# A change to a kernel

A Trainium2 kernel in raw Bass. Each change is traced through the code before it is run; then its result is given, and at the end why.

## The inputs

From the reference program:

~~~python
D_MODEL = 1024
BATCH = 1
SEQ = 256
DEPTH = 1
PLE_DIM = 256
HEAD_DIM = 64
A_Q_HEADS = 8
A_KV_HEADS = 2
A_GROUP = A_Q_HEADS // A_KV_HEADS
A_WINDOW = 128
B_HEADS = 8
B_PATTERNS = ((128, 1), (512, 4), (2048, 16))
N_HEADS_TOTAL = A_Q_HEADS + B_HEADS
A_Q = A_Q_HEADS * HEAD_DIM
A_KV = A_KV_HEADS * HEAD_DIM
B_W = B_HEADS * HEAD_DIM
D_IN = A_Q + 2 * A_KV + 3 * B_W
D_MIX = A_Q + B_W
D_FF = 2816
NUM_BUCKETS = 32
MAX_DISTANCE = 2048
BLOCK = 128
EPS = 1e-6
NEG_INF = -1e30
DEPTH_2 = 2
CTX_LEN = 256
GRID_W = 64
N_HEADS = 8
N_KV_HEADS = 2
KV_GROUP = N_HEADS // N_KV_HEADS
HEAD_DIM_2 = 128
ATTN_WIDTH = N_HEADS * HEAD_DIM_2
KV_WIDTH = N_KV_HEADS * HEAD_DIM_2
ROPE_AXIS_DIM = HEAD_DIM_2 // 2
ROPE_THETA = 10000.0
Q_BLOCK = 128
HYENA_WIDTH = D_MODEL // 2
HYENA_PROJ = 3 * HYENA_WIDTH
SHORT_CONV = 3
FILTER_EMB = 33
FILTER_BANDS = (FILTER_EMB - 1) // 2
FILTER_HIDDEN = 64
FILTER_OUT_GAIN = 0.05
DECAY_TARGET = 1e-2
FAST_DECAY_PCT = 0.3
SLOW_DECAY_PCT = 1.5
def setup_inputs(seed=0):
    out = dict(first_inputs(seed))
    for name, value in second_inputs(seed + 1).items():
        if name != "x":
            out[name + "_2"] = value
    return out
def setup_inputs(seed=0):
    import zlib
    import numpy as np
    out = dict(_drawn_inputs(seed))
    spreads = {}
    factors = {'sinks': 8.0,
     'ffn2_post_g': 3.675,
     'ple_pre_g': 4.846,
     'ctx_2': 3.844,
     'b_mod_2': 4.042,
     'q_norm_2': 8.0,
     'k_norm_2': 8.0,
     'conv_b_2': 8.0,
     'filt_freq_2': 3.848}
    for name, (base, spread) in spreads.items():
        noise = np.random.default_rng([zlib.crc32(name.encode()), seed]).standard_normal(out[name].shape)
        drawn = base * np.exp(spread * noise) if base else spread * noise
        out[name] = jnp.asarray(drawn.astype(out[name].dtype))
    for name, factor in factors.items():
        out[name] = (out[name] * factor).astype(out[name].dtype)
    return out
~~~

## The kernel

This version passes the check below. Parts that the changes do not touch are left out, as marked.

~~~python
from contextlib import ExitStack
import numpy as np
import concourse.bass as bass
from concourse import mybir
F32 = mybir.dt.float32
F32R = mybir.dt.float32r
ALU = mybir.AluOpType
ACT = mybir.ActivationFunctionType
AX = mybir.AxisListType
P = 128
D = 1024
KT = D // P
TX = 256
TB = 2 * TX
DFF = 2816
FT = DFF // P
EPS = 1e-6
CH = 2048
RING = 3
AHEAD = 2
# ... lines 21 to 57 left out
    col = np.tile(np.arange(64, dtype=np.float32), TX // 64)
# ... lines 59 to 63 left out
    lin = np.linspace(0.0, 1.0, TX, dtype=np.float32)[:, None]
# ... lines 65 to 90 left out
    at, used = {}, []
# ... lines 92 to 107 left out
FIRST, TOTAL = {}, 0
for _name, _n in STAGES:
    FIRST[_name] = TOTAL
# ... lines 111 to 114 left out
OUT_BANK = ((4, 7), (5, 0))
# ... lines 116 to 125 stand in the diff
FILTER_LOADS = 16 * 11
SWAP = [p ^ 1 for p in range(32)]
HY_FIRST = (("hy", 4), ("hy", 6), ("hy", 8), ("hy", 10))
# ... lines 129 to 135 stand in the diff
X_SHARED = (3, 5, 7)
# ... lines 137 to 146 left out
LATER_RING = 4
# ... lines 148 to 169 left out
def lin(i, step, const):
    return const if i is None else i * step + const
# ... lines 172 to 185 left out
def two_blocks_kernel(nc, d):
    with ExitStack() as ctx:
        sems = {}
        def S(name):
            if name not in sems:
                sems[name] = ctx.enter_context(nc.semaphore(name))
            return sems[name]
        K = 1024
# ... lines 194 to 196 left out
        def at(name, shape, off, dt=F32):
            assert off + 4 * int(np.prod(shape[1:])) <= slab, name
            return nc.alloc_sbuf_tensor_at(name, shape, dt, offset=base + off)
        X = at("X", [P, KT, TB], 0)
# ... lines 201 to 206 left out
        AHI2, ALO2 = AHL2[:, 0, :, :], AHL2[:, 1, :, :]
# ... lines 208 to 219 left out
        A = 144 * K
# ... lines 221 to 226 left out
        LRAW = [at(f"LRAW{n}", [P, 4, TX], off * K) for n, off in enumerate((120, 124, 128, 188))]
        LACC = [at(f"LACC{n}", [P, 4, TX], off * K) for n, off in enumerate((132, 136, 140, 176, 180, 184))]
        MROW1 = at("MROW1", [P, 512], 200 * K)
        SQ1, SQ2 = at("SQ1", [P, KT, TX], A), at("SQ2", [P, KT, TB], A)
# ... lines 231 to 251 left out
        FWS = [at("FWS0", [P, 2, HW], A + 44 * K), at("FWS1", [P, 2, HW], 136 * K)]
        HBR = [at("HBR0", [1, HW], 138 * K), at("HBR1", [1, HW], 140 * K)]
        ZF = [at("ZF0", [FH + FE, P], A + 31 * K), at("ZF1", [FH + FE, P], 136 * K)]
        FW = [[at(f"FW{l}{i}", [P, FH], off + 256 * i) for i in range(3)] for l, off in enumerate((129 * K, 137 * K))]
# ... lines 256 to 261 stand in the diff
        A2HI, A2LO = at("A2HI", [P, KT, TB], A + 16 * K, F32R), at("A2LO", [P, KT, TB], A + 32 * K, F32R)
        MG = at("MG", [P, KT, TB], A)
        YF, OUTS = at("YF", [P, KT, TX], A + 16 * K), at("OUTS", [P, 2, D], A + 24 * K)
        GU = at("GU", [P, RING, 2, TX], 192 * K)
        SIL = at("SIL", [P, RING, TB], 192 * K)
# ... lines 267 to 269 left out
        RT = at("RT", [P, TB], 200 * K)
        QROOT = RT[:, TX:TX + P]
        ODD = at("ODD", [P, 2, P], 200 * K)
        PAR = at("PAR", [P, 4, P], 202 * K)
# ... lines 274 to 281 left out
        MOD = sm("MOD", [P, 2, 48, 2])
        GM = sm("GM", [P, 2, 2, 8, 2])
        HG = sm("HG", [P, 2, 8])
        SC = sm("SC", [P, 4 + 8 * 32])
        STD, RC = sm("STD", [P, 32]), sm("RC", [P, 32])
        NM, SMX, RS = sm("NM", [P, 2, 8]), sm("SMX", [P, 2, 8]), sm("RS", [P, 2, 8])
# ... lines 288 to 290 left out
        PS = ctx.enter_context(nc.psum_tensor("PS", [P, 8, 512], F32))
# ... lines 292 to 298 left out
        def over_tiles(ap, n):
            return ap.unsqueeze(1).broadcast_to([P, n, ap.shape[1]])
# ... lines 301 to 319 left out
            return [ring2(j, n)[:, t, :] for t in range(2)]
# ... lines 321 to 326 stand in the diff
            before = max(c for c in range(q) if WIN_BANK[c] == WIN_BANK[q])
# ... lines 328 to 343 left out
        def acc_ready(eng, stage, inst, m, n):
# ... lines 345 to 348 left out
            else:
                eng.wait_ge(S("pe_done"), FIRST[stage] + FT // 2)
        def stat_row(n_norm, t):
            return PS[:, STAT_BANK[n_norm], 0:P * t]
        def rms_row(n_norm):
            return RT[:, 0:TX] if n_norm in COPIED else PS[:, ROW_BANK[n_norm], 0:TX]
        def grouped(n_norm, t):
# ... lines 356 to 362 stand in the diff
                eng.wait_ge(S("mod_used"), MAIN)
            else:
                eng.wait_ge(S("pe_done"), FIRST["mix0"])
# ... lines 366 to 387 left out
        def _(sp):
            def load(i, c, src, dst, half=lambda ap, t: ap[:, t * (ap.shape[1] // 2):(t + 1) * (ap.shape[1] // 2), :]):
                if c >= RING:
                    sp.wait_ge(S("lo_done"), lin(i, 3, split_parts(c - RING)))
                if c < HALVED:
                    for part, sem in enumerate((f"raw{c}", f"raw_end{c}")):
                        ks = slice(KT // 2 * part, KT // 2 * part + KT // 2)
# ... lines 395 to 399 left out
            def cols(w, n_first, k=KT, width=2 * P):
# ... lines 401 to 531 left out
        def _(pool):
# ... lines 533 to 556 left out
            def tap_weights(layer):
                pool.wait_ge(S(("filter", "late")[layer]), FILTER_LOADS)
                for r, op in enumerate((ALU.add, ALU.subtract)):
                    pool.tensor_tensor(FWS[layer][:, r, :], FW4[layer][:, 0:HW], FW4[layer][:, HW:2 * HW], op).then_inc(S("f_w"), 1)
            def x_update(u, ks=range(KT)):
# ... lines 562 to 567 stand in the diff
                    pool.tensor_tensor(SQ2[:, k, TX:TB], X[:, k, TX:TB], RT[:, TX:TB], ALU.mult).then_inc(S("xrc"), 1)
# ... lines 569 to 571 left out
            for h in range(2):
                pool.dma_start(KS[64 - 64 * h:128 - 64 * h, :], Z[64 * h:64 * h + 64, 4, :]).then_inc(S("ks"), 16)
# ... lines 574 to 580 left out
            x_update(2)
# ... lines 582 to 587 stand in the diff
                    front = HY[:, 8:12, TX * g:TX * g + P]
                    back = HY[:, 8:12, TX * g + P:TX * g + TX][:, :, ::-1]
                    for r, op in enumerate((ALU.add, ALU.subtract)):
# ... lines 591 to 608 left out
        def _(act):
            def split_w(i, c):
                if c >= TOTAL:
                    return
                act.wait_ge(S(f"raw{c % RING}"), lin(i, 32, 32 * (c // RING + 1)))
                if c >= RING:
                    act.wait_ge(S("pe_done"), lin(i, 3, c - RING + 1))
                act.activation(WHI[:, c % RING, :], RAW[:, c % RING, :], ACT.Copy).then_inc(S("hi_done"), 1)
# ... lines 617 to 644 left out
            def norm_std(n_norm, t):
                act.wait_ge(S("n_ss"), n_norm + 1)
                if n_norm in ROW_BANK:
                    act.activation(grouped(n_norm, t), PS[:, STAT_BANK[n_norm], 0:32 * t], ACT.Sqrt, scale=1.0 / D, bias=EPSC[:, 0:1])\
                       .then_inc(S("n_std"), 1)
                else:
                    act.activation(RT[:, 0:P * t], stat_row(n_norm, t), ACT.Sqrt, scale=1.0 / D, bias=EPSC[:, 0:1])\
                       .then_inc(S("n_std"), 1)
# ... lines 653 to 655 left out
            def context_row(n_norm):
                act.wait_ge(S("n_bcc"), CTX_DONE[n_norm])
                act.activation(RT[:, TX:TB], PS[:, CTX_BANK[n_norm], 0:TX], ACT.Copy).then_inc(S("n_rtc"), 1)
# ... lines 659 to 816 left out
            def mod_tile(first, k, v):
                return MOD[:, layer, first + k, v:v + 1]
# ... lines 819 to 824 left out
            def modulated(n_norm, inst, which, shift, t, ready, squared=0):
                n = P * t
                squares(lambda k: X[:, k, 0:n], lambda k: SQ2[:, k, 0:n], ready, range(squared, KT))
                norm_std(n_norm, t)
                for k in range(KT):
                    act.wait_ge(S("xm"), KT * inst + k + 1)
                    act.activation(AHI2[:, k, 0:TX], SQ2[:, k, 0:TX], ACT.Identity, bias=mod_tile(shift, k, 0))\
                       .then_inc(S("act_hi"), 1)
                    if t == 4 and k == 1:
                        context_row(n_norm)
                if t == 4 and layer == 0:
                    ctx_modulated(inst, which, shift)
            def ctx_modulated(inst, which, shift, ks=range(KT)):
                for k in ks:
                    act.wait_ge(S("xrc"), KT * inst + k + 1)
                    act.activation(SQ2[:, k, TX:TB], SQ2[:, k, TX:TB], ACT.Identity,
                                   scale=GM[:, layer, which, k, 1:2], bias=mod_tile(shift, k, 1)).then_inc(S("xmc"), 1)
# ... lines 842 to 847 stand in the diff
            for layer in range(2):
                nt = TB if layer == 0 else TX
                y_done = 4 if layer == 0 else 6
                if layer == 0:
# ... lines 852 to 858 stand in the diff
                    act.wait_ge(S("h_ss"), 6 * layer + pair + 1)
                    act.wait_ge(S("qkv_ev"), 6 * layer + pair + 2)
                    q2 = QKV[:, 2 * pair:2 * pair + 2, 0:nt]
                    act.activation(HSQ[:, :, 0:nt], q2, ACT.Square).then_inc(S("h_sq"), 1)
                    act.activation(q2, q2, ACT.Identity, scale=par("q_norm_2", layer)).then_inc(S("h_gain"), 1)
# ... lines 864 to 872 stand in the diff
                    act.wait_ge(S("y_tr"), sum(GROUPS[:layer]) + g + 1)
                    act.activation(VTT[g][:, :, :], PS[:, 4:6, :], ACT.Copy).then_inc(S("y_vt"), 1)
                def odd_part(y):
                    act.wait_ge(S("y_inv"), 4 * layer + y + 1)
                    act.activation(ODD[:, :, :], PS[:, 6, TX:TB].rearrange("p (m n) -> p m n", m=2), ACT.Copy).then_inc(S("y_odd"), 1)
# ... lines 878 to 881 left out
                def gated_hi():
                    act.wait_ge(S("y_h"), y_done)
                    for m in range(HT):
                        act.activation(HHI[:, m, 0:nt], HY[:, 8 + m, 0:nt], ACT.Copy).then_inc(S("hh_hi"), 1)
# ... lines 886 to 911 left out
                def exps(u):
# ... lines 913 to 915 left out
                    for t in range(2):
                        src = PS[:, 2 * s + t, :] if grp == 0 else PS[:, 2 * s, TX * t:TX * t + TX]
                        n = TB if grp == 0 else TX
                        col = h * tq + 2 * grp + t
                        act.activation(PB[:, s, t, 0:n], src, ACT.Exp, scale=RC[:, col:col + 1],
                                       bias=NM[:, s, t:t + 1], accum_out=SMX[:, s, t:t + 1]).then_inc(S("b_ex"), 1)
                for q, (kind, m0) in enumerate(WIN[layer]):
                    c = FIRST[f"win{layer}"] + q
# ... lines 924 to 930 stand in the diff
                        spectrum_out(0, 2)
# ... lines 932 to 951 left out
                    act.wait_ge(S("pe_done"), c + 1)
                    if kind == "hy":
                        hyena_tiles(q, m0)
                    else:
                        act.activation(QKV[:, m0:m0 + 2, 0:win_n(layer, q)], win_out(layer, q), ACT.Copy).then_inc(S("qkv_ev"), 1)
                    if q == KEYS[layer]:
                        act.wait_ge(S("qkv_ev"), 6 * layer + 1)
                        act.activation(key_squares(layer), QKV[:, 8:10, :].rearrange("p a (b n) -> p (a b) n", n=TX), ACT.Square)\
                           .then_inc(S("h_sq"), 1)
# ... lines 961 to 967 stand in the diff
                    if u % 2 == 0 and u and u // 2 + 2 < len(units) // 2:
# ... lines 969 to 1030 left out
                if layer == 1:
                    act.activation(A2HI[:, :, TX:WIDE], MOD[:, 1, 24:32, 0:1].broadcast_to([P, KT, 2]), ACT.Copy).then_inc(S("act_hi"), 1)
# ... lines 1033 to 1035 left out
                if layer == 1:
# ... lines 1037 to 1041 left out
                        out_squares([k])
# ... lines 1043 to 1049 stand in the diff
                else:
                    modulated(9, 1, 1, 24, t, updated, 4)
                inst = 2 + layer
                def silus2(i, j, c):
# ... lines 1054 to 1062 left out
                    act.wait_ge(S("pe_done"), lin(i, 3, c + 1))
                    if j >= RING:
                        act.wait_ge(S("h"), lin(i, 3, FT * inst + j - RING + 1))
# ... lines 1066 to 1077 stand in the diff
                            spectrum_out(1, ct)
# ... lines 1079 to 1081 left out
            squares(lambda k: X[:, k, 0:TX], lambda k: SQ1[:, k, :], lambda k: act.wait_ge(S("xd"), 2 * KT + k + 1))
            act.wait_ge(S("n_ss"), 13)
            act.activation(STD[:, 0:2], PS[:, 6, 0:2], ACT.Sqrt, scale=1.0 / D, bias=EPSC[:, 0:1]).then_inc(S("n_std"), 1)
# ... lines 1085 to 1090 left out
        def _(dve):
            def split_w(i, c):
                if c >= TOTAL:
                    return
                dve.wait_ge(S("hi_done"), lin(i, 3, split_parts(c)))
                dve.tensor_tensor(WLO[:, c % RING, :], RAW[:, c % RING, :], WHI[:, c % RING, :].bitcast(F32), ALU.subtract)\
                   .then_inc(S("lo_done"), 1)
# ... lines 1098 to 1109 left out
            def mod_sums(rows, layer, r):
                g, row, _ = PAR_AT["b_mod_2"]
                bias = PAR[:, g, row + 48 * layer:row + 48 * layer + 48].rearrange("p (r b c) -> p r b c", r=3, b=4)
# ... lines 1113 to 1123 left out
            def later_sums(j):
                for i in range(3 * (j - LATER_AT), 3 * (j - LATER_AT) + 3):
# ... lines 1126 to 1131 left out
                    for v, a in enumerate(later_accs(i)):
                        raw, col = LRAW[i % LATER_RING][:, :, :], SC[:, 4 + 32 * k + v:4 + 32 * k + v + 1]
# ... lines 1134 to 1189 left out
            def norm_row(n_norm, t, between=None):
                dve.wait_ge(S("n_std"), n_norm + 1)
                if n_norm in ROW_BANK:
                    dve.reciprocal(grouped_half(n_norm, 0), grouped_half(n_norm, 0)).then_inc(S("n_rt"), 1)
                    if t == 4:
                        dve.reciprocal(grouped_half(n_norm, 1), grouped_half(n_norm, 1)).then_inc(S("n_rt2"), 1)
                    if between:
                        between()
                    dve.wait_ge(S("n_bc"), ROWS_DONE[n_norm])
                    if n_norm in COPIED:
                        dve.tensor_copy(RT[:, 0:TX], PS[:, ROW_BANK[n_norm], 0:TX]).then_inc(S("n_copy"), 1)
                        dve.wait_ge(S("n_copy"), COPIED.index(n_norm) + 1)
                    return
                dve.reciprocal(RT[:, 0:P * t], RT[:, 0:P * t]).then_inc(S("n_rt"), 1)
                dve.wait_ge(S("n_rt"), n_norm + 1)
# ... lines 1205 to 1275 left out
                    dve.tensor_tensor(GU[:, j % RING, :, :], ringw(j)[:, :, 0:TX], GU[:, j % RING, :, :], ALU.add).then_inc(S("gu_sum"), 1)
# ... lines 1277 to 1429 left out
            def modulated(n_norm, inst, a_inst, which, shift, t, extra=0, between=None):
                halves = t // 2
                norm_row(n_norm, t, between)
                def low(k):
                    dve.wait_ge(S("act_hi"), KT * a_inst + extra + k + 1)
                    dve.scalar_tensor_tensor(out=ALO2[:, k, 0:TX], in0=SQ2[:, k, 0:TX], scalar=MOD[:, layer, shift + k, 0:1],
                                             in1=AHI2[:, k, 0:TX].bitcast(F32), op0=ALU.add, op1=ALU.subtract)\
                       .then_inc(S("act_lo"), 1)
                for k in range(KT):
                    dve.scalar_tensor_tensor(out=SQ2[:, k, 0:TX], in0=X[:, k, 0:TX], scalar=GM[:, layer, which, k, 0:1],
                                             in1=rms_row(n_norm), op0=ALU.mult, op1=ALU.mult).then_inc(S("xm"), 1)
                    if k >= 2:
                        low(k - 2)
                low(KT - 2)
# ... lines 1444 to 1457 stand in the diff
                def keys():
                    dve.wait_ge(S("h_krow"), layer + 1)
                    for kv in range(2):
                        dve.scalar_tensor_tensor(out=QKV[:, 8 + kv, :], in0=QKV[:, 8 + kv, :], scalar=par("k_norm_2", layer),
                                                 in1=key_bank(layer, kv), op0=ALU.mult, op1=ALU.mult).then_inc(S("h_kn"), 1)
                def turned_round(r):
# ... lines 1464 to 1471 left out
                    dve.tensor_tensor(BR[:, :, :], BR[:, :, :], over_tiles(ROPE[:, 1, :], 2), ALU.mult).then_inc(S("h_sin"), 1)
# ... lines 1473 to 1481 left out
# ... lines 1482 to 1490 stand in the diff
                        dve.wait_ge(S("hy_taps"), turn + 1)
                        dve.scalar_tensor_tensor(out=y3[:, :, 0:TX - 1], in0=u3[:, :, 1:TX],
                                                 scalar=par("conv_w_2", 36 * layer + 24 + m), in1=y3[:, :, 0:TX - 1],
                                                 op0=ALU.mult, op1=ALU.add).then_inc(S("hy_taps"), 1)
                        if m >= 8:
                            dve.wait_ge(S("hy_taps"), turn + 2)
                            dve.tensor_tensor(HY[:, m, 0:nt], HY[:, m, 0:nt], HY[:, m - 4, 0:nt], ALU.mult).then_inc(S("hy_v"), 1)
# ... lines 1498 to 1552 left out
                def maxima(u):
# ... lines 1554 to 1559 left out
                    col = h * tq + 2 * grp
                    dve.tensor_tensor(NM[:, s, 0:2], NM[:, s, 2:4], RC[:, col:col + 2], ALU.mult).then_inc(S("b_nm"), 1)
# ... lines 1562 to 1570 left out
                def attended(u):
                    grp, h = units[u]
# ... lines 1573 to 1579 stand in the diff
                            key_roots()
                        elif q == 6:
# ... lines 1582 to 1595 left out
                        elif q == 10:
                            turned_round(2)
                            keys_lo()
                            summed(2)
# ... lines 1600 to 1606 stand in the diff
                            spectra(1)
                            key_roots()
                        elif q == 8:
# ... lines 1610 to 1698 left out
                def gated_update(src, m, gate, sem):
                    for v in range(nt // TX):
                        g = slice(TX * v, TX * v + TX)
                        dve.scalar_tensor_tensor(out=X[:, m, g], in0=src[:, g], scalar=MOD[:, layer, gate + m, v:v + 1],
# ... lines 1703 to 1713 stand in the diff
                for j in range(4):
                    c = FIRST[f"out{layer}"] + j
                    split_w(None, c + AHEAD)
                    for t in range(2):
                        if j == 3 and t == 0:
                            dve.wait_ge(S("out_half"), layer + 1)
                        else:
                            dve.wait_ge(S("pe_done"), c + 1)
# ... lines 1722 to 1725 left out
                dve.wait_ge(S("xo"), xo_now)
# ... lines 1727 to 1733 stand in the diff
                    dve.tensor_copy(STD[:, 16 + 2 * j:18 + 2 * j], ringw(j)[:, :, TX])
                    dve.tensor_tensor(SIL[:, j, :].rearrange("p (t n) -> p t n", t=2), ringw(j)[:, :, 0:TX], over_tiles(RT[:, 0:TX], 2), ALU.mult)\
                       .then_inc(S("gu_sum"), 1)
# ... lines 1737 to 1739 left out
                    dve.scalar_tensor_tensor(out=HB2[:, j, 0:TX], in0=SIL[:, j, TX:TB], scalar=STD[:, 17 + 2 * j:18 + 2 * j],
                                             in1=SIL[:, j, 0:TX], op0=ALU.add, op1=ALU.mult).then_inc(S("h"), 1)
                def hidden2(i, j, c):
# ... lines 1743 to 1748 left out
                    if layer == 1 and i is None and j < UNNORMED:
                        unnormed(j)
# ... lines 1751 to 1757 stand in the diff
                    other = ring2(j, nt)[:, 1:2, :] if layer == 0 else SIL[:, j % RING:j % RING + 1, TX:TB]
                    dve.tensor_tensor(HB2[:, bass.ds(lin(i, 3, j), 1), 0:nt], SIL[:, j % RING:j % RING + 1, 0:nt], other, ALU.mult)\
# ... lines 1760 to 1765 left out
                    later_columns()
# ... lines 1767 to 1781 stand in the diff
            dve.wait_ge(S("out_tr"), 2)
            for a in range(2):
                dve.tensor_scalar(OUTS[:, 0, 512 * a:512 * a + 512], PS[:, OUT_BANK[0][a], :], STD[:, 2:3], None, ALU.mult)\
                   .then_inc(S("out_ev0"), 1)
        @block.tensor
        def _(pe):
# ... lines 1788 to 1796 left out
            def by_columns(i, c, outs, hi, lo, n, k_tiles=KT, width=2 * P, ready=None, between=None):
                chunk_ready(i, c)
                if ready:
                    one_bank = n == TX and len(outs) == 2
                    for k in range(k_tiles):
                        ready(k)
                        for t, out in enumerate(outs):
                            last = product(out, *weights(c, t, k, width), hi[:, k, 0:n], lo[:, k, 0:n],
                                           k == 0 and not (one_bank and t), k == k_tiles - 1, shared=True)
                    last.then_inc(S("pe_done"), 1)
                    return
                for t, out in enumerate(outs):
                    for k in range(k_tiles):
                        last = product(out, *weights(c, t, k, width), hi[:, k, 0:n], lo[:, k, 0:n], k == 0, k == k_tiles - 1)
                    if between and t == 0:
                        between(last)
                last.then_inc(S("pe_done"), 1)
# ... lines 1814 to 1911 left out
            def spare(bank, count):
                for _ in range(count):
                    pe.matmul(PS[:, bank, 0:TX], IDENT[:, :], ONES[:, :].unsqueeze(1).broadcast_to([P, 2, P]), start=True, stop=True)
# ... lines 1915 to 1939 left out
            def n_stat(n_norm):
                return 4 if n_norm in (8, 9, 10) else 2
            def norm_sums(n_norm, t, src, ks=range(KT)):
                for k in ks:
                    pe.wait_ge(S("n_sq"), KT * n_norm + k + 1)
                    v = t // 2
                    for g in range(4):
                        tokens = src[:, k, 0:P * t].rearrange("p (v g n) -> p g v n", v=v, g=4)[:, g, :, :]
                        out = PS[32 * g:32 * g + 32, STAT_BANK[n_norm], 0:64 * v].rearrange("p (v n) -> p v n", v=v)
# ... lines 1949 to 1956 stand in the diff
                        pe.wait_ge(S("n_rt2"), CTX_DONE[n_norm])
                    bank = CTX_BANK[n_norm] if v else ROW_BANK[n_norm]
                    for g in range(4):
                        last = pe.matmul(PS[:, bank, 64 * g:64 * g + 64], IDENT[:, 32 * g:32 * g + 1].broadcast_to([P, P]),
                                         grouped_half(n_norm, v), start=True, stop=True)
                    last.then_inc(S("n_bcc" if v else "n_bc"), 1)
# ... lines 1963 to 1965 left out
            def wait_k(sem, before):
                return lambda k: pe.wait_ge(S(sem), before + k + 1)
# ... lines 1968 to 2180 left out
            for j in range(4):
# ... lines 2182 to 2188 left out
                by_columns(None, FIRST["ple_gate"] + j, [out[:, 0, :], out[:, 1, :]], AHI1, ALO1, TX,
                           ready=wait_k("act_lo", 4 * KT) if j == 0 else None, between=norms)
# ... lines 2191 to 2197 left out
            for layer in range(2):
                nt = TB if layer == 0 else TX
                if layer == 0:
# ... lines 2201 to 2203 left out
                    spare(0, 3)
                    norm_sums(8, 4, SQ2, range(5, KT))
                    spectrum_tile(3, range(1))
# ... lines 2207 to 2219 stand in the diff
                    pe.wait_ge(S("hy_taps"), 24 * layer + 16)
                    for kv in range(2):
# ... lines 2222 to 2234 left out
                def query_sums(pair):
                    pe.wait_ge(S("h_sq"), 5 * layer + pair + 2)
                    for h in (2 * pair, 2 * pair + 1):
                        for t in range(tq):
# ... lines 2239 to 2242 left out
                            else:
                                col = TX + (h - 6) * tq + t
# ... lines 2245 to 2351 left out
                for q, (kind, m0) in enumerate(WIN[layer]):
                    c, n = FIRST[f"win{layer}"] + q, win_n(layer, q)
                    out = win_out(layer, q)
                    outs = [out[:, 0, :], out[:, 1, :]]
                    if layer == 0 and q == 1:
# ... lines 2357 to 2371 stand in the diff
                def values_turned():
# ... lines 2373 to 2407 left out
                hyena_tiles(0, (3,)).then_inc(S("pe_done"), 1)
# ... lines 2409 to 2412 left out
                hyena_tiles(1, range(2, 4)).then_inc(S("pe_done"), 1)
# ... lines 2414 to 2436 left out
                for j in range(4):
# ... lines 2438 to 2446 left out
                    by_columns(None, FIRST[f"out{layer}"] + j, out_tiles(j, nt), AHI2, ALO2, nt,
                               ready=wait_k("mg_lo", KT * layer) if j == 0 else None, between=first_tile if j == 3 else None)
# ... lines 2449 to 2455 left out
                def gained_ready(k):
                    if k == 3:
# ... lines 2458 to 2464 stand in the diff
                    if layer == 1 and i is None and j < UNNORMED:
                        if j == 0:
                            pe.wait_ge(S("xo"), 2 * KT + 6)
                        by_columns(i, c, [ringw(j)[:, t, 0:WIDE] for t in range(2)], A2HI, A2LO, WIDE, ready=gained_ready if j == 0 else None)
# ... lines 2469 to 2475 stand in the diff
                        pe.wait_ge(S("h"), lin(i, 3, FT * inst + j - RING + 1))
                    out = ring2(j, nt)
                    outs = [out[:, 0, :], out[:, 1, :]]
                    if i is None and j == 0 and layer == 0:
                        by_halves(c, outs, AHI2, ALO2, ("act_lo", 6 * KT), ("ctx_lo", KT))
                    else:
                        by_columns(i, c, outs, AHI2, ALO2, nt,
                                   ready=wait_k("act_lo", KT * (6 + 2 * layer)) if i is None and j == 0 else None)
# ... lines 2484 to 2515 left out
~~~

## The check

Each version is built for the chip and then run in the instruction-level simulator with its race detector on. The run must end, and the outputs must be finite and agree with the reference within bounds. A version can fail by a data race, a semaphore race, a deadlock, NaN or inf, wrong values, a read of memory that it has not written, or a refusal by the build. The simulator fills memory that was never written with NaN and refuses most reads of bytes that still belong to an earlier tile. The race detector takes semaphore waits and drains, with what follows from them, as order. Queue order serves between TensorE's matmuls and transposes, except in the row-tile case below; on another engine it does not order a compute instruction's write after an earlier compute instruction's read, whatever the distance. It also counts as data races, when nothing orders them, two engines on one PSUM bank and 32-partition quadrant, reads included; two matmuls from different row tiles of one tiling mode into one bank and quadrant; and two Pool instructions in which different Q7 cores both read or both write the same 16 partitions, the cores being counted from each operand's start partition. A wait on an engine's compute instruction covers its earlier compute instructions. Most reads of SBUF or PSUM bytes last written under another tensor's name are refused, padding included.

## Change 1, to the kernel above

~~~diff
--- before.py
+++ after.py
@@ -116,10 +116,11 @@
 CTX_BANK = {8: 5, 9: 7, 10: 7}
 CTX_DONE = {8: 1, 9: 2, 10: 3}
 ROWS_DONE = {n: i + 1 for i, n in enumerate(ROW_BANK)}
-COPIED = (1, 5, 11)
+COPIED = (1, 5, 10, 11)
 UNNORMED = 2
 WIDE = TX + 2
-NORMED_AT = 9 * KT + 1
+WIN_AT, GU_AT, NORMED_AT = 7 * KT, 8 * KT + 1, 9 * KT + 2
+UNROOTED = 2
 MIX_BANK = (6, 0, 6, 0)
 SCORE_BANK = (0, 3, 0, 0)
 MODC = 24
@@ -129,7 +130,7 @@
 HY_GATE = (("hy", 0), ("hy", 2))
 QUERIES = (("q", 0), ("q", 2), ("q", 4), ("q", 6))
 WIN = (HY_FIRST + (("kv", 8),) + HY_GATE + QUERIES + (("kv", 10),),
-       HY_FIRST + HY_GATE + (("kv", 8),) + QUERIES + (("kv", 10),))
+       (HY_FIRST[1], HY_FIRST[0]) + HY_FIRST[2:] + HY_GATE + (("kv", 8),) + QUERIES + (("kv", 10),))
 WIN_BANK = (0, 2, 4, 6, 0, 2, 0, 2, 0, 2, 0, 4)
 HY_TURN = [{c: n for n, c in enumerate(c for c, (kind, _) in enumerate(w) if kind == "hy")} for w in WIN]
 KEYS = (4, 6)
@@ -256,6 +257,7 @@
         FU = [at("FU0", [P, 4, P], A + 24 * K), at("FU1", [P, 4, P], 132 * K)]
         HA = [at("HA0", [P, 3, P], A + 28 * K), at("HA1", [P, 3, P], 128 * K)]
         HY = at("HY", [P, 12, TB], A + 24 * K)
+        GXHI, GXLO = (at(n, [P, KT, WIDE], A + 16 * K + 4 * KT * WIDE * i, F32R) for i, n in enumerate(("GXHI", "GXLO")))
         YS = at("YS", [P, 2, CTILES, TX], A + 32 * K)
         VTT = [at("VTT0", [P, 2, HW], 128 * K), at("VTT1", [P, 2, HW], 140 * K)]
         UD = at("UD", [P, 2, 2, HT, P], A + 24 * K)
@@ -321,6 +323,8 @@
         def win_out(layer, c):
             b = WIN_BANK[c]
             return PS[:, b:b + 2, :] if win_n(layer, c) == TB else PS[:, b, :].rearrange("p (t n) -> p t n", t=2)
+        def unrooted_out(q):
+            return PS[:, 2 - 2 * q:4 - 2 * q, :]
         def win_n(layer, c):
             return TB if layer == 0 or WIN[layer][c][0] == "kv" else TX
         def bank_free(eng, layer, q):
@@ -356,7 +360,7 @@
             a = TX if n_norm in COPIED else 0
             return RT[:, a:a + 32 * t]
         def grouped_half(n_norm, v):
-            a = TX if n_norm in COPIED else 64 * v
+            a = (TX if n_norm in COPIED else 0) + 64 * v
             return RT[:, a:a + 64]
         def filter_tables(eng, layer):
             if layer == 0:
@@ -562,6 +566,10 @@
                 for k in ks:
                     pool.wait_ge(S("xt"), KT * u + k + 1)
                     pool.tensor_tensor(X[:, k, 0:TX], X[:, k, 0:TX], TU[:, k, :], ALU.add).then_inc(S("xu"), 1)
+            def x_over_rms():
+                pool.wait_ge(S("n_copy"), COPIED.index(10) + 1)
+                for k in range(KT):
+                    pool.tensor_tensor(SQ2[:, k, 0:TX], X[:, k, 0:TX], RT[:, 0:TX], ALU.mult).then_inc(S("xrc"), 1)
             def ctx_over_rms(inst):
                 pool.wait_ge(S("n_rtc"), inst + 1)
                 for k in range(KT):
@@ -582,6 +590,8 @@
             add_squares(3, 6)
             x_update(3, [k for k in range(KT) if k not in X_SHARED])
             for layer in range(2):
+                if layer == 1:
+                    x_over_rms()
                 ctx_over_rms(2 * layer)
                 pool.wait_ge(S("hy_v"), HT * (layer + 1))
                 for g in range(GROUPS[layer]):
@@ -842,6 +852,9 @@
                     if k > ks[0]:
                         ctx_hi(inst, k - 1)
                 ctx_hi(inst, ks[-1])
+            def x_hi(k):
+                act.wait_ge(S("xmc"), 2 * KT + k + 1)
+                act.activation(AHI2[:, k, 0:TX], SQ2[:, k, 0:TX], ACT.Copy).then_inc(S("ctx_hi"), 1)
             def ctx_hi(inst, k):
                 act.wait_ge(S("xmc"), KT * inst + k + 1)
                 act.activation(AHI2[:, k, TX:TB], SQ2[:, k, TX:TB], ACT.Copy).then_inc(S("ctx_hi"), 1)
@@ -852,7 +865,25 @@
                     modulated(8, 0, 0, 0, 4, lambda k: (embedding_added(k), act.wait_ge(S("c_ev"), 4)))
                 else:
                     root_table()
-                    modulated(10, 2, 0, 0, 4, lambda k: act.wait_ge(S("xd"), 2 * (k + 1)))
+                    for k in range(KT):
+                        act.wait_ge(S("xd"), 2 * (k + 1))
+                        if k == 0:
+                            act.activation(GXHI[:, :, TX:WIDE], MOD[:, 1, 0:8, 0:1].broadcast_to([P, KT, 2]), ACT.Copy)\
+                               .then_inc(S("act_hi"), 1)
+                        act.activation(GXHI[:, k, 0:TX], X[:, k, 0:TX], ACT.Identity, scale=GM[:, 1, 0, k, 0:1]).then_inc(S("act_hi"), 1)
+                        act.activation(SQ2[:, k, :], X[:, k, :], ACT.Square).then_inc(S("n_sq"), 1)
+                    split_w(None, FIRST["win1"] + AHEAD)
+                    norm_std(10, 4)
+                    for k in range(KT):
+                        act.wait_ge(S("xrc"), 2 * KT + k + 1)
+                        act.activation(SQ2[:, k, 0:TX], SQ2[:, k, 0:TX], ACT.Identity, scale=GM[:, 1, 0, k, 0:1], bias=mod_tile(0, k, 0))\
+                           .then_inc(S("xmc"), 1)
+                        if k:
+                            x_hi(k - 1)
+                        if k == 4:
+                            split_w(None, FIRST["win1"] + AHEAD + 1)
+                    x_hi(KT - 1)
+                    context_row(10)
                 def query_pair(pair):
                     if pair == 0 and layer == 0:
                         act.wait_ge(S("h_kn"), 2)
@@ -864,9 +895,17 @@
                 def hyena_tiles(q, m0):
                     if layer == 0 and m0 < HT:
                         act.wait_ge(S("y_tr"), 2)
+                    src = win_out(layer, q)
+                    if layer == 1 and q < UNROOTED:
+                        src = SIL[:, q, :].rearrange("p (t n) -> p t n", t=2)
+                        act.wait_ge(S("gu_sum"), 2 * FT + q + 1)
+                        for t in range(2):
+                            col = 20 + 2 * q + t
+                            act.activation(src[:, t, :], src[:, t, :], ACT.Identity, bias=STD[:, col:col + 1]).then_inc(S("gu_lo"), 1)
+                        act.wait_ge(S("gu_lo"), 2 * FT + 2 * q + 2)
                     for t in range(2):
                         m = m0 + t
-                        act.activation(HY[:, m, 0:nt], win_out(layer, q)[:, t, :], ACT.Identity,
+                        act.activation(HY[:, m, 0:nt], src[:, t, :], ACT.Identity,
                                        scale=par("conv_w_2", 36 * layer + 12 + m), bias=par("conv_b_2", 12 * layer + m))\
                            .then_inc(S("hy_mid"), 1)
                 def turned_out(g):
@@ -924,7 +963,8 @@
                     if layer == 1 and q == 11:
                         early_roots()
                         queries_hi(1)
-                    split_w(None, c + AHEAD)
+                    if layer == 0 or q >= UNROOTED:
+                        split_w(None, c + AHEAD)
                     if q == 9 and layer == 0 or q == 10 and layer == 1:
                         keys_hi()
                     if layer == 0 and q == 0:
@@ -961,7 +1001,7 @@
                     if kind == "q":
                         query_pair(m0 // 2)
                     if layer == 1 and q in (1, 2):
-                        ctx_modulated(2, 0, 0, range(4 * q - 4, 4 * q))
+                        ctx_modulated(3, 0, 0, range(4 * q - 4, 4 * q))
                 for u, (grp, h) in enumerate(units):
                     if u and u + 1 < len(units):
                         exps(u + 1)
@@ -1043,7 +1083,7 @@
                     split_w(None, FIRST["gu1"] + AHEAD)
                     norm_std(11, 2)
                     for k in range(KT):
-                        act.wait_ge(S("xm"), KT * 3 + k + 1)
+                        act.wait_ge(S("xm"), KT * 2 + k + 1)
                         act.activation(AHI2[:, k, 0:TX], SQ2[:, k, 0:TX], ACT.Identity, bias=mod_tile(24, k, 0)).then_inc(S("act_hi"), 1)
                         if k == 4:
                             split_w(None, FIRST["gu1"] + AHEAD + 1)
@@ -1066,12 +1106,12 @@
                     if layer == 0:
                         act.activation(SIL[:, j % RING, 0:nt], ring2(j, nt)[:, 0, :], ACT.Silu).then_inc(S("sil"), 1)
                     elif unnormed:
-                        act.wait_ge(S("gu_sum"), 2 * FT + j + 1)
+                        act.wait_ge(S("gu_sum"), 2 * FT + UNROOTED + j + 1)
                         act.activation(SIL[:, j, 0:TX], SIL[:, j, 0:TX], ACT.Silu, bias=STD[:, 16 + 2 * j:17 + 2 * j]).then_inc(S("sil"), 1)
                     else:
                         act.activation(SIL[:, j % RING, :].rearrange("p (t n) -> p t n", t=2), ringw(j)[:, :, TX:TB], ACT.Copy)\
                            .then_inc(S("gu_lo"), 1)
-                        act.wait_ge(S("gu_sum"), lin(i, 3, 2 * FT + j + 1))
+                        act.wait_ge(S("gu_sum"), lin(i, 3, 2 * FT + UNROOTED + j + 1))
                         act.activation(SIL[:, j % RING, 0:TX], SIL[:, j % RING, 0:TX], ACT.Silu).then_inc(S("sil"), 1)
                     if layer == 0 and i is None and j < 3:
                         for ct in ((0, 1), (2,), (3,))[j]:
@@ -1444,14 +1484,26 @@
                 low(KT - 1)
                 if halves == 2 and layer == 0:
                     ctx_low(inst)
-            def ctx_low(inst, ks=range(KT)):
+            def ctx_low(inst, ks=range(KT), cols=slice(TX, TB)):
                 for k in ks:
                     dve.wait_ge(S("ctx_hi"), KT * inst + k + 1)
-                    dve.tensor_tensor(ALO2[:, k, TX:TB], SQ2[:, k, TX:TB], AHI2[:, k, TX:TB].bitcast(F32), ALU.subtract)\
+                    dve.tensor_tensor(ALO2[:, k, cols], SQ2[:, k, cols], AHI2[:, k, cols].bitcast(F32), ALU.subtract)\
                        .then_inc(S("ctx_lo"), 1)
             for layer in range(2):
                 nt = TB if layer == 0 else TX
-                modulated(8 + 2 * layer, 2 * layer, 5 + 2 * layer, 0, 0, 4)
+                def unrooted(q):
+                    dve.wait_ge(S("pe_done"), FIRST["win1"] + q + 1)
+                    dve.tensor_copy(STD[:, 20 + 2 * q:22 + 2 * q], unrooted_out(q)[:, :, TX])
+                    dve.tensor_tensor(SIL[:, q, :].rearrange("p (t n) -> p t n", t=2), unrooted_out(q)[:, :, 0:TX], over_tiles(RT[:, 0:TX], 2),
+                                      ALU.mult).then_inc(S("gu_sum"), 1)
+                if layer == 0:
+                    modulated(8, 0, 5, 0, 0, 4)
+                else:
+                    norm_row(10, 4, lambda: split_w(None, FIRST["win1"] + AHEAD))
+                    ctx_low(2, range(4), slice(0, TX))
+                    unrooted(0)
+                    ctx_low(2, range(4, KT), slice(0, TX))
+                    split_w(None, FIRST["win1"] + AHEAD + 1)
                 def key_roots():
                     dve.wait_ge(S("h_std"), 3 * layer + 1)
                     dve.reciprocal(key_root(layer), key_root(layer)).then_inc(S("h_kr"), 1)
@@ -1482,9 +1534,10 @@
                 def tapped(q, m0):
                     n = HY_TURN[layer][q]
                     dve.wait_ge(S("hy_mid"), 12 * layer + 2 * n + 2)
+                    src = SIL[:, q, :].rearrange("p (t n) -> p t n", t=2) if layer == 1 and q < UNROOTED else win_out(layer, q)
                     for t in range(2):
                         m, turn = m0 + t, 24 * layer + 4 * n + 2 * t
-                        u3 = win_out(layer, q)[:, t, :].rearrange("p (g n) -> p g n", n=TX)
+                        u3 = src[:, t, :].rearrange("p (g n) -> p g n", n=TX)
                         y3 = HY[:, m, 0:nt].rearrange("p (g n) -> p g n", n=TX)
                         dve.scalar_tensor_tensor(out=y3[:, :, 1:TX], in0=u3[:, :, 0:TX - 1], scalar=par("conv_w_2", 36 * layer + m),
                                                  in1=y3[:, :, 1:TX], op0=ALU.mult, op1=ALU.add).then_inc(S("hy_taps"), 1)
@@ -1573,7 +1626,9 @@
                     dve.wait_ge(S("b_pv"), u0 + u + 1)
                     dve.tensor_copy(QKV[:, h, TX * grp:TX * grp + TX], PS[:, 6 + u % 2, 0:TX]).then_inc(S("b_o"), 1)
                 for q, (kind, m0) in enumerate(WIN[layer]):
-                    if q != 11:
+                    if layer == 1 and q == 1:
+                        unrooted(1)
+                    if q != 11 and (layer == 0 or q >= UNROOTED):
                         split_w(None, FIRST[f"win{layer}"] + q + AHEAD)
                     if layer == 0:
                         if q == 5:
@@ -1600,7 +1655,7 @@
                             convolved(3)
                     else:
                         if q in (1, 2):
-                            ctx_low(2, range(4 * q - 4, 4 * q))
+                            ctx_low(3, range(4 * q - 4, 4 * q))
                         elif q == 6:
                             spectra(0)
                         elif q == 7:
@@ -1703,11 +1758,11 @@
                                                  in1=X[:, m, g], op0=ALU.mult, op1=ALU.add).then_inc(S(sem), 1)
                 def gained_low(ks):
                     if ks[0] == 0:
-                        dve.wait_ge(S("act_hi"), 8 * KT + 1)
+                        dve.wait_ge(S("act_hi"), GU_AT + 1)
                         dve.tensor_tensor(A2LO[:, :, TX:WIDE], MOD[:, 1, 24:32, 0:1].broadcast_to([P, KT, 2]),
                                           A2HI[:, :, TX:WIDE].bitcast(F32), ALU.subtract).then_inc(S("act_lo"), 1)
                     for k in ks:
-                        dve.wait_ge(S("act_hi"), 8 * KT + 1 + k + 1)
+                        dve.wait_ge(S("act_hi"), GU_AT + 1 + k + 1)
                         dve.scalar_tensor_tensor(out=A2LO[:, k, 0:TX], in0=X[:, k, 0:TX], scalar=GM[:, 1, 1, k, 0:1],
                                                  in1=A2HI[:, k, 0:TX].bitcast(F32), op0=ALU.mult, op1=ALU.subtract)\
                            .then_inc(S("act_lo"), 1)
@@ -1727,7 +1782,7 @@
                 if layer == 0:
                     modulated(9, 1, 6, 1, 24, 4)
                 else:
-                    modulated(11, 3, 9, 1, 24, 2, extra=1, between=lambda: split_w(None, FIRST["gu1"] + AHEAD))
+                    modulated(11, 3, 9, 1, 24, 2, extra=2, between=lambda: split_w(None, FIRST["gu1"] + AHEAD))
                 inst = 2 + layer
                 def unnormed(j):
                     dve.wait_ge(S("pe_done"), FIRST["gu1"] + j + 1)
@@ -1751,7 +1806,7 @@
                         return
                     split_w(i, c + AHEAD)
                     if layer == 1:
-                        dve.wait_ge(S("gu_lo"), lin(i, 3, 2 * FT + j + 1 - UNNORMED))
+                        dve.wait_ge(S("gu_lo"), lin(i, 3, 2 * FT + 2 * UNROOTED + j + 1 - UNNORMED))
                         both = SIL[:, j % RING, :].rearrange("p (t n) -> p t n", t=2)
                         dve.tensor_tensor(both, ringw(j)[:, :, 0:TX], both, ALU.add).then_inc(S("gu_sum"), 1)
                     dve.wait_ge(S("sil"), lin(i, 3, FT * inst + j + 1))
@@ -1767,15 +1822,27 @@
                 else:
                     steps(dve, f"gu{layer}", hidden2, tail=1)
                 down(f"dn{layer}", inst, HB2, SHI2, SLO2, nt)
+                def scaled_low(k):
+                    if k == 0:
+                        dve.wait_ge(S("act_hi"), WIN_AT + 1)
+                        dve.tensor_tensor(GXLO[:, :, TX:WIDE], MOD[:, 1, 0:8, 0:1].broadcast_to([P, KT, 2]),
+                                          GXHI[:, :, TX:WIDE].bitcast(F32), ALU.subtract).then_inc(S("act_lo"), 1)
+                    dve.wait_ge(S("act_hi"), WIN_AT + 1 + k + 1)
+                    dve.scalar_tensor_tensor(out=GXLO[:, k, 0:TX], in0=X[:, k, 0:TX], scalar=GM[:, 1, 0, k, 0:1],
+                                             in1=GXHI[:, k, 0:TX].bitcast(F32), op0=ALU.mult, op1=ALU.subtract).then_inc(S("act_lo"), 1)
                 for m in range(KT):
                     acc_ready(dve, f"dn{layer}", inst, m, nt)
                     gated_update(acc(m, nt), m, 40, "xd")
+                    if layer == 0 and m:
+                        scaled_low(m - 1)
                     if layer == 1 and m % 2:
                         for k in (m - 1, m):
                             dve.wait_ge(S("xd"), 2 * KT + k + 1)
                             dve.tensor_scalar(YF[:, k, :], X[:, k, 0:TX], par("norm_final_2", k), None, ALU.mult).then_inc(S("yf"), 1)
                     if layer == 0 and m == 1:
                         split_w(None, FIRST["win1"] + AHEAD - 1)
+                if layer == 0:
+                    scaled_low(KT - 1)
             dve.wait_ge(S("n_std"), 13)
             dve.reciprocal(STD[:, 2:4], STD[:, 0:2]).then_inc(S("n_rt"), 1)
             dve.wait_ge(S("n_rt"), 13)
@@ -1949,8 +2016,8 @@
                         last = pe.matmul(out, ONES[:, 0:32], tokens, start=k == 0, stop=k == KT - 1)
                     if k == KT - 1:
                         last.then_inc(S("n_ss"), 1)
-            def norm_rows(n_norm):
-                for v in range(n_stat(n_norm) // 2):
+            def norm_rows(n_norm, vs=None):
+                for v in vs or range(n_stat(n_norm) // 2):
                     if v == 0:
                         pe.wait_ge(S("n_rt"), n_norm + 1)
                     else:
@@ -2207,13 +2274,13 @@
                     norm_rows(8)
                     spectrum_tile(3, range(1, 2))
                 else:
-                    norm_sums(10, 4, SQ2, range(6, KT - 1))
-                    pe.wait_ge(S("xd"), 4)
-                    spare(1, 2)
-                    norm_sums(10, 4, SQ2, range(KT - 1, KT))
-                    spare(1, 2)
-                    norm_rows(10)
-                    spare(1, 2)
+                    pe.wait_ge(S("xd"), 8)
+                def scaled_ready(k):
+                    if k == 3:
+                        norm_sums(10, 4, SQ2, range(6, KT))
+                    if k == 6:
+                        norm_rows(10, [0])
+                    pe.wait_ge(S("act_lo"), WIN_AT + 1 + k + 1)
                 tq = nt // P
                 def key_sums():
                     pe.wait_ge(S("h_sq"), 5 * layer + 1)
@@ -2357,15 +2424,22 @@
                         pe.wait_ge(S("s_ev"), 4)
                     if 4 <= q <= 10:
                         bank_free(pe, layer, q)
+                    if layer == 1 and q == 4:
+                        pe.wait_ge(S("gu_sum"), 2 * FT + UNROOTED)
                     if q == 11:
                         pe.wait_ge(S("y_mul"), (24, 36)[layer])
                         pe.wait_ge(S("h_kn"), 2 * layer + 2)
                     if layer == 1 and q == KEYS[1]:
-                        pe.wait_ge(S("ctx_lo"), 3 * KT)
+                        pe.wait_ge(S("ctx_lo"), 4 * KT)
                     if q == 0 and layer == 0:
                         by_halves(c, outs, AHI2, ALO2, ("act_lo", 5 * KT), ("ctx_lo", 0))
-                    elif q == 0:
-                        by_columns(None, c, outs, AHI2, ALO2, n, ready=wait_k("act_lo", KT * (5 + 2 * layer)))
+                    elif layer == 1 and q < UNROOTED:
+                        outs = [unrooted_out(q)[:, t, 0:WIDE] for t in range(2)]
+                        by_columns(None, c, outs, GXHI, GXLO, WIDE, ready=scaled_ready if q == 0 else None)
+                        if q == 0:
+                            norm_rows(10, [1])
+                    elif layer == 1 and q == UNROOTED:
+                        by_columns(None, c, outs, AHI2, ALO2, n, ready=wait_k("ctx_lo", 2 * KT))
                     else:
                         by_columns(None, c, outs, AHI2, ALO2, n, between=lambda last: within(q))
                     behind(q)
@@ -2458,7 +2532,7 @@
                         norm_sums(11, 2, SQ2, range(4, KT))
                     if k == 5:
                         norm_rows(11)
-                    pe.wait_ge(S("act_lo"), 8 * KT + 1 + k + 1)
+                    pe.wait_ge(S("act_lo"), GU_AT + 1 + k + 1)
                 def gate_up2(i, j, c):
                     if layer == 0 and i is None and j == 2:
                         pe.wait_ge(S("s_ev"), 6)
@@ -2469,7 +2543,7 @@
                         return
                     if layer == 1:
                         if j >= RING:
-                            pe.wait_ge(S("gu_sum"), lin(i, 3, 2 * FT + j - RING + 1))
+                            pe.wait_ge(S("gu_sum"), lin(i, 3, 2 * FT + UNROOTED + j - RING + 1))
                         by_pairs(i, c, ringw(j), AHL2, ready=wait_k("act_lo", NORMED_AT) if i is None and j == UNNORMED else None)
                         return
                     if j >= RING:
~~~

### Trace

1. Hunks in order.
- Constants: norm 10 joins `COPIED`; `WIN_AT`=56, `GU_AT`=65, `NORMED_AT`=74, `UNROOTED`=2.
- `WIN[1]`: order becomes hy6, hy4, hy8, hy10.
- `GXHI`, `GXLO` [P,8,258] F32R at A+16K.
- `unrooted_out(q)`: banks 2-3 for q=0, banks 0-1 for q=1.
- `grouped_half`: offset TX+64v when copied.
- Pool `x_over_rms`: SQ2[:,k,0:TX], `n_copy`, `xrc`.
- ACT `x_hi`, and a new layer-1 opening: `act_hi`, `n_sq`, `xmc`, `ctx_hi`.
- ACT `hyena_tiles` through SIL and STD[20:24]; `split_w` moved; `ctx_modulated(3)`; `xm`, `gu_sum` counts.
- DVE: `ctx_low` with `cols`, `unrooted`, `tapped` from SIL, `scaled_low`, counts.
- PE: `norm_rows(vs)`, `scaled_ready`, new `by_columns` calls, counts.

2. `act_hi`. Layer 0 ends at instance 6, so the count is 7·8=56. The new opening adds 1+8, reaching 65=`GU_AT`. The A2HI broadcast makes 66, its eight tiles 74. `modulated(11,3,9,...,extra=2)` waits 72+2+k+1=75+k, which matches. `act_lo` runs the same way: `scaled_low` adds 9, `gained_low` adds 9, giving 74=`NORMED_AT`. At k=0 the PE waits 58, covering the broadcast subtraction at 57.

3. `xm`. Norm 10 no longer increments it: 8 after norm 8, 16 after norm 9, 17..24 for norm 11. ACT waits `KT * 2 + k + 1`=17..24. DVE's `inst` argument enters no wait in the printed part.

4. `xrc`, `xmc`, `ctx_hi`, `ctx_lo`. Pool: instance 0 gives 1..8, instance 1 gives 9..16 (call left out), `x_over_rms` 17..24, `ctx_over_rms(2)` 25..32. ACT waits `xrc` 17+k, increments `xmc` 17..24; `x_hi` waits 17+k and increments `ctx_hi` 17..24. `ctx_low(2,...)` waits 17+k. `ctx_modulated(3)` waits 25+k, and `ctx_low(3)` ends `ctx_lo` at 32=`4 * KT`. The PE at q=2 waits 17+k. Every wait meets its own producer.

5. `n_copy`. `COPIED.index(10) + 1`=3, and norm 11 becomes 4; both are computed from the tuple. Pool reads RT[0:TX] only after the copy, and its SQ2 write follows the PE's reads of the squares by `n_ss` → `n_std` → `n_rt` → `n_bc` → `n_copy`.

6. RT layout for norm 10. `grouped(10,4)` is RT[256:384]; the halves are [256:320] and [320:384]. Does `context_row(10)`, writing RT[256:512], overwrite them before the PE reads? It waits `n_bcc`≥3, posted by the last matmul of `norm_rows(10,[1])`, which follows `norm_rows(10,[0])`; the Trainium skill, PSUM — Partial Sum Buffer, says matmuls complete in program order. Closed by that wait. The DVE copy to RT[0:256] is disjoint.

7. Deadlock in the opening? ACT at k waits `xd` 2(k+1), writes GXHI k. DVE `scaled_low(m-1)` comes after `gated_update(m)`, so `xd` is already due. PE: k=3 runs `norm_sums(10, range(6,8))`, needing squares that need only `xd` 16 from the finished down stage. ACT `split_w(win1+2)` waits `pe_done`≥c−2=FIRST["win1"], meaning chunks up to the last down chunk. k=6: `n_rt` 11 comes from DVE `norm_row` after `scaled_low(7)`, which needs only ACT. `between` needs ACT's split, issued before `norm_std`. ACT's second split at k=4 waits FIRST+1, chunk q=0, which ends after k=6,7. `unrooted(0)` waits the same. `context_row(10)` needs `norm_rows(10,[1])`, directly after q=0. PE q=1 needs only weight chunk win1+1, split earlier. No cycle appears.

8. `gu_sum`, `gu_lo`. Before layer 1, `gu_sum`=44. `unrooted` gives 45, 46; ACT waits 44+q+1. Later waits add `UNROOTED`. `gu_lo` gets four extra increments, 45..48; ACT waits 46, 48; DVE's later wait adds `2 * UNROOTED`. Consistent.

9. STD[20:24]. The `tensor_copy` carries no increment, but the next DVE instruction increments `gu_sum`, and a wait covers earlier instructions of that engine. `unnormed` uses columns 16..19 only. Other users of 20..23 are not in the printed lines.

10. PSUM banks at q=0. `outs` are banks 2 and 3 with n=258, so `one_bank` is false and each group starts at k=0. Are the down accumulators there already read? The PE waits `xd`≥8 (m=0..3) in place of 4; at k=0 it also waits `act_lo` 58, issued after `gated_update(1)`. The mapping `acc(m)` is left out. With nt=512, one bank per m would put m=2,3 in banks 2,3, which `xd` 8 covers. At q=1, banks 0,1 are covered too, and q=2,3 (banks 4, 6) follow `act_lo` 65, after `gated_update(7)`. STAT_BANK[10] and ROW_BANK[10] are left out; CTX_BANK[10]=7 is clear of 0..3.

11. Reuse of banks 0..3. q=4 writes bank 0, read by `unrooted(1)`; `pe.wait_ge(S("gu_sum"), 2 * FT + UNROOTED)`=46 covers it, and so covers `unrooted(0)` on banks 2,3 before q=5. Only DVE reads the q=0 and q=1 results in these banks now, so ACT and DVE do not meet over them. DVE's copy from ROW_BANK precedes ACT's bank-7 read through `n_copy` → `xrc`.

12. GX bytes. Each is 8·258·4=8256 B: A+16384..A+24640 and A+24640..A+32896. SQ2 ends at A+16384, no overlap. HY starts at A+24576 with 2048 B per tile, so GXHI's tail and GXLO cover tiles 0..3 and the first 128 B of tile 4 (A+32768). Does ACT write HY tile 4 while the PE reads GXLO? q=0 is now hy6: tiles 6,7 at A+36864 onward, clear. q=1 writes tiles 4,5 after `gu_sum` 46, which follows `pe_done` FIRST+2, the end of the last GX read. Tiles 0..3 come at q=4,5. The swap closes this.

13. Does the swap disturb later counts? Turns follow position, and the gate at m=8 reads m−4=4, tapped at turn 1 before turn 2; m=10 reads 6. `hy_taps` waits on DVE cover the earlier taps.

14. Earlier contents under GX. ACT's first GXHI write follows `xd`≥2; DVE's GXLO writes follow ACT's. The region held A2HI/A2LO-range tensors; the addresses of HB2, SHI2, SLO2 are left out. By the printed `acc_ready` branch, an accumulator is ready at FIRST+11 chunks, but its other branch is left out, so whether the down matmuls still read this region at `xd` 2 cannot be settled. All 258 columns are written under the GX names before the PE reads.

15. SIL slots 0,1. DVE writes them after the whole down stage, which follows the layer-0 Silu readers through `h`. ACT's in-place bias waits `gu_sum`; its own re-read waits `gu_lo`; `tapped` waits `hy_mid`. `unrooted(1)` reads RT[0:256]; later writers of RT are partly left out. ACT's in-place SQ2 write waits `xrc`; its AHI2 write waits `xmc`, long after gate-up reads.

16. Values. (W·(X·g))·rms⁻¹ + W·shift equals the modulated product; column TX carries the shift MOD[:,1,0:8,0]. Operands: one PSUM input per DVE instruction, Pool on SBUF only, F32R written by ACT and DVE as for AHI2, width 258 ≤ 512.

17. Weighing. Counts and the HY overlap close on printed lines. Open points rest on left-out lines (steps 9, 10, 14, 15). The riskiest new access is the HY tile 4 write over GXLO's tail, closed by `act.wait_ge(S("gu_sum"), 2 * FT + q + 1)` together with the swapped order. The forecast is a pass, with a data race as the likeliest alternative.

Verdict before the run: it passes the check (chance of passing: 66 in 100).

### Result

The version passed the check. It also gave the right result on a Trainium2 chip.

## Why change 1 passed

A near version deadlocked:

~~~text
DeadlockException: Deadlock detected!
simulate(): machine quiescent with 57 timeline(s) still parked — deadlock:
  core 0 I-15487: parked on SemWait { wait: SyncWait { sync_type: semaphore, id: 228, ant_name: Some("act_lo"), wait_mode: sem_ge_imm, wait_value: Some(75), wait_reg: None }, receive_overhead_ns: 29 }
  core 0 I-15508:
~~~

From that version to this one:

~~~diff
--- before.py
+++ after.py
@@ -1084,5 +1084,5 @@
                     norm_std(11, 2)
                     for k in range(KT):
-                        act.wait_ge(S("xm"), KT * 3 + k + 1)
+                        act.wait_ge(S("xm"), KT * 2 + k + 1)
                         act.activation(AHI2[:, k, 0:TX], SQ2[:, k, 0:TX], ACT.Identity, bias=mod_tile(24, k, 0)).then_inc(S("act_hi"), 1)
                         if k == 4:
~~~

The change turns many semaphore counts at once, and the easiest to miss belongs to code that is otherwise untouched. The rule comes from the code: a wait must name a value that its producers reach. `xm` is incremented in DVE's `modulated`, eight times a call. Replacing the norm-10 call by `norm_row(10, 4, ...)` leaves three calls: norm 8 gives 1..8, norm 9 gives 9..16, norm 11 gives 17..24. The line `act.wait_ge(S("xm"), KT * 2 + k + 1)` asks for 17..24 and matches.

The near version kept `KT * 3 + k + 1`, that is 25..32, while the printed increments end at 24. ACT then never issues the `AHI2` activations, so `act_hi` stays at 74, DVE's `low(0)` waits for 75 and never increments `act_lo`. The message shows I-15487 parked on `act_lo` at 75. That is likely the PE's `wait_k("act_lo", NORMED_AT)` at k=0, since 74+0+1=75; the message is cut before it names the `xm` wait.

The riskiest memory overlap, `HY` tile 4 over the last 128 B of `GXLO`, is closed by the swapped order in `WIN` and `act.wait_ge(S("gu_sum"), 2 * FT + q + 1)`; no run of a version without these is shown.

The trace in hindsight. Step 3 decided it: `xm` ends at 24 and ACT waits 17..24. Its last sentence is false as written: DVE's `modulated` passes `inst` to `ctx_low(inst)` under `if halves == 2 and layer == 0:`, and that waits on `ctx_hi`. The norm-11 call, in layer 1 with t=2, does not reach it, so the slip changes nothing. Steps 2, 4, 8 and 12 recount correctly.

Step 7 holds in "waits `pe_done`≥c−2=FIRST["win1"]": the line waits `c - RING + 1` with c=FIRST["win1"]+2, which is FIRST["win1"]+2−3+1=FIRST["win1"]; `RING = 3` makes that c−2, as the step says. Step 16's "F32R written by ACT and DVE as for AHI2" is weak, resting on likeness to passing code, not false.

Steps 9, 10, 14 and 15 rested on left-out lines (`acc(m)`, STAT_BANK, ROW_BANK, HB2/SHI2/SLO2 addresses, writers of RT and STD); step 10 guessed one bank per m. The pass under the race detector settles these for the check.

To carry over. When a change removes a call that increments a semaphore, recount every later wait on that semaphore, including waits in branches that the change otherwise leaves alone.
